# A change to a kernel

A Trainium2 kernel in Tile. Each change is traced through the code before it is run; then its result is given, and at the end why.

## The inputs

From the reference program:

~~~python
D_MODEL = 1024
BATCH = 1
SEQ = 256
DEPTH = 2
N_MIXERS = 2
HEAD_DIM = 64
N_HEADS = D_MODEL // HEAD_DIM
N_RWKV = (DEPTH + 1) // 2
N_MOBA = DEPTH // 2
DECAY_LORA = max(32, int(round(1.8 * D_MODEL ** 0.5 / 32)) * 32)
AAA_LORA = max(32, int(round(1.8 * D_MODEL ** 0.5 / 32)) * 32)
GATE_LORA = max(32, int(round(0.6 * D_MODEL ** 0.8 / 32)) * 32)
GN_EPS = HEAD_DIM * 1e-5
MOBA_BLOCK = 256
MOBA_TOPK = 3
Q_CHUNK = 128
ROPE_THETA = 10000.0
D_FF = -(-8 * D_MODEL // (3 * 256)) * 256
ALPHA = (2 * DEPTH) ** 0.25
BETA = (8 * DEPTH) ** -0.25
LN_EPS = 1e-5
kernel_name = 'rwkv7_moba_deepnorm_hybrid'
_drawn_inputs = setup_inputs
def setup_inputs(seed: int = 0) -> dict:
    key = jax.random.key(seed)
    ks = iter(jax.random.split(key, 32))
    C, H, N, F = D_MODEL, N_HEADS, HEAD_DIM, D_FF
    nrm = lambda shape, s: jax.random.normal(next(ks), shape, jnp.float32) * s
    return {
        'x': nrm((BATCH, SEQ, C), 1.0),
        'rwkv_mu': jax.random.uniform(next(ks), (N_RWKV, 6, C), jnp.float32),
        'rwkv_w_rkv': nrm((N_RWKV, 3, C, C), C ** -0.5),
        'rwkv_w0': jax.random.uniform(next(ks), (N_RWKV, C), jnp.float32, -5.0, 0.5),
        'rwkv_w1': nrm((N_RWKV, C, DECAY_LORA), C ** -0.5),
        'rwkv_w2': nrm((N_RWKV, DECAY_LORA, C), 0.5 * DECAY_LORA ** -0.5),
        'rwkv_a0': nrm((N_RWKV, C), 0.1),
        'rwkv_a1': nrm((N_RWKV, C, AAA_LORA), C ** -0.5),
        'rwkv_a2': nrm((N_RWKV, AAA_LORA, C), 0.5 * AAA_LORA ** -0.5),
        'rwkv_g1': nrm((N_RWKV, C, GATE_LORA), C ** -0.5),
        'rwkv_g2': nrm((N_RWKV, GATE_LORA, C), GATE_LORA ** -0.5),
        'rwkv_k_k': 0.85 + nrm((N_RWKV, C), 0.05),
        'rwkv_k_a': 1.0 + nrm((N_RWKV, C), 0.05),
        'rwkv_r_k': nrm((N_RWKV, H, N), 0.1),
        'rwkv_gn_g': 1.0 + nrm((N_RWKV, C), 0.05),
        'rwkv_gn_b': nrm((N_RWKV, C), 0.02),
        'rwkv_w_o': nrm((N_RWKV, C, C), BETA * C ** -0.5),
        'moba_w_qkv': nrm((N_MOBA, C, 3 * C), C ** -0.5),
        'moba_w_o': nrm((N_MOBA, C, C), BETA * C ** -0.5),
        'ffn_w_in': nrm((DEPTH, C, 2 * F), C ** -0.5),
        'ffn_w_down': nrm((DEPTH, F, C), BETA * F ** -0.5),
        'ln_mix_g': 1.0 + nrm((DEPTH, C), 0.05),
        'ln_mix_b': nrm((DEPTH, C), 0.02),
        'ln_ffn_g': 1.0 + nrm((DEPTH, C), 0.05),
        'ln_ffn_b': nrm((DEPTH, C), 0.02),
    }
def setup_inputs(seed=0):
    import zlib
    import numpy as np
    out = dict(_drawn_inputs(seed))
    spreads = {}
    factors = {'rwkv_w1': 8.0,
     'rwkv_w2': 8.0,
     'rwkv_a0': 6.288,
     'rwkv_k_k': 8.0,
     'rwkv_k_a': 5.326,
     'rwkv_gn_g': 6.049,
     'rwkv_gn_b': 8.0}
    for name, (base, spread) in spreads.items():
        noise = np.random.default_rng([zlib.crc32(name.encode()), seed]).standard_normal(out[name].shape)
        drawn = base * np.exp(spread * noise) if base else spread * noise
        out[name] = __import__('jax').numpy.asarray(drawn.astype(out[name].dtype))
    for name, factor in factors.items():
        out[name] = (out[name] * factor).astype(out[name].dtype)
    return out
~~~

## The kernel

This version passes the check below. Parts that the changes do not touch are left out, as marked.

~~~python
import math
from contextlib import ExitStack
import concourse.bass as bass
import concourse.tile as tile
from concourse import mybir
from concourse._compat import with_exitstack
F32 = mybir.dt.float32
F32R = mybir.dt.float32r
AF = mybir.ActivationFunctionType
ALU = mybir.AluOpType
AX = mybir.AxisListType
PSUM = bass.MemoryType.PSUM
D = 1024
T = 256
H = 16
HD = 64
KT = D // 128
FF = 2816
NJ = FF // 128
C = 64
NC = T // C
ALPHA = 4.0 ** 0.25
LN_EPS = 1e-5
GN_EPS = HD * 1e-5
DEC = math.exp(-0.5)
# ... lines 26 to 35 stand in the diff
MARGIN = 0.9
# ... lines 37 to 43 stand in the diff
SPLITR = True
LATE = 0.93
FENCE = True
GQ = -1
# ... lines 48 to 55 stand in the diff
BON = 'pool'
BONW = 'g'
ORDERED = False
PL = {'wo0': [0, 1, 2, 3, 4, 5, 6, 7, 8, 9, 10, 11], 'qkv': [0, 1, 2, 3, 4, 5, 6, 7], 'wo1': [4, 5, 6, 7], 'v': [0, 1, 2, 3, 4, 5, 6, 7], 'in1': [2, 3]}
LD = {}
MIXV = 'dve'
MIXG = 'pool'
def LEADS(specs):
    res, n = {}, {}
    for i, x in enumerate(specs):
        k = n[x[0]] = n.get(x[0], -1) + 1
        if x[0] in LD:
            a, b, c = LD[x[0]]
            if a <= k < b:
                res[i] = c
    return res
def POOLED(specs):
    res, n = set(), {}
    for i, x in enumerate(specs):
        k = n[x[0]] = n.get(x[0], -1) + 1
        if k in PL.get(x[0], ()):
            res.add(i)
    return res
MU, W0, A0, KK, KA, RK, GNG, GNB = 0, 48, 56, 64, 72, 80, 88, 96
ORDER = mybir.DependencyInfo(mybir.DependencyClass.NoSync, mybir.DependencyReason.DATA)
class Stream:
    def __init__(self, engines, wp, slot, specs, I, gates):
# ... lines 83 to 85 left out
        self.wp, self.slot, self.specs, self.I, self.gates = wp, slot, specs, I, gates
        self.nl = self.nu = 0
        self.raw, self.sp, self.freed, self.done, self.ring = {}, {}, {}, {}, []
        self.split = [Event() for _ in specs]
        self.used = [Event() for _ in range(len(specs) + 1)]
    def load(self, upto):
        while self.nl < len(self.specs) and (self.nl < upto or self.specs[self.nl][1] == "native"):
            i = self.nl
            name, kind, a, b, rows, src = self.specs[i]
            if kind == "native":
                raw = self.slot([1024], f"nat{i}")
            else:
                raw = self.wp.tile([128, 1024], F32, tag="raw", name=f"raw{i}", bufs=RAW)
# ... lines 99 to 106 left out
    def run(self):
        for i, (name, kind, a, b, rows, src) in enumerate(self.specs):
# ... lines 109 to 119 left out
            hl = []
            for t in ("hi", "lo")[:1 if kind in ("stack", "cast") else 2]:
                if kind in ("keep", "cast"):
                    x = self.slot([1024], f"{t}{i}", F32R)
                else:
                    x = self.wp.tile([128, 1024], F32R, tag=t, name=f"{t}{i}", bufs=SPL)
                hl.append(x[:rows, :a * b].rearrange("p (a b) -> p a b", a=a))
# ... lines 127 to 248 left out
class Engine:
    def __init__(self, tc, eng, name, clk):
        self.tc, self.eng, self.name, self.clk, self.last, self.held = tc, eng, name, clk, None, None
    def __getattr__(self, op):
        f = getattr(self.eng, op)
        def call(*args, **kw):
            ins = f(*args, **kw).ins
            self.clk.charge(self.name, op, args, kw)
            if op != "dma_start":
                held = self.last if self.clk.ordered else self.held
                if held is not None:
# ... lines 260 to 268 left out
class Issue:
    def __init__(self, clk):
        self.clk, self.now, self.parts, self.n = clk, 0.0, [], 0
    def add(self, rank, gen, thin=False):
        self.parts.append([rank, self.n, 0.0, gen, self.clk.floor, thin])
        self.n += 1
    def reach(self, ev, *aps):
        ev.t = max(self.now, self.clk.ready(*aps))
# ... lines 277 to 283 left out
    def when(self, y):
# ... lines 285 to 290 left out
        return self.clk.ready(*(y if isinstance(y, (tuple, list)) else (y,)))
    def run(self):
        while self.parts:
            self.now = max(self.now, self.clk.free.get("PE", 0.0))
            known = [(t, p) for t, p in ((self.when(p[2]), p) for p in self.parts) if t is not None]
            self.now = max(self.now, min(t for t, _ in known))
            ready = [(t, p) for t, p in known if t <= self.now]
            low = self.clk.low(self.now)
            t, part = min(ready, key=lambda x: (low and x[1][5], x[1][0], x[1][1]))
            part[4] = self.clk.floor = max(part[4], t)
            try:
                part[2] = next(part[3])
# ... lines 303 to 308 stand in the diff
    def s2(name, key, cb, kind="split"):
        for q in range(4):
            specs.append((name, kind, 2, 512, 128, a[key][cb * 4 + q]))
    def ffn(i):
        for n in range(2 * FIRST):
            specs.append((f"in{i}", "split", 4, 256, 128, a[f"w_if{i}"][n]))
# ... lines 315 to 323 stand in the diff
        if p == W2AT:
            for n in range(2):
                specs.append(("w2", "keep", 1, 1024, 128, a["w_2"][n]))
        if p == SELAT:
            specs.append(("sel", "cast", KT, 128, 48, a["selT"]))
    for p in range(KT):
        s1("r", "w_r", p)
# ... lines 331 to 340 left out
    for n, cb in enumerate((0, 2, 4, 1, 3, 5)):
        s2("qkv", "w_qkv", cb, "keep" if n == 0 else "split")
    for q in range(4):
        for cb in range(2):
# ... lines 345 to 348 left out
def trunk(ctx, tc, a, out):
# ... lines 350 to 353 left out
    const = ctx.enter_context(tc.tile_pool(name="const", bufs=1))
    wp = ctx.enter_context(tc.tile_pool(name="wp", bufs=2))
    sm = ctx.enter_context(tc.tile_pool(name="sm", bufs=2))
    tp = ctx.enter_context(tc.tile_pool(name="tp", bufs=NSLOT))
    pp = ctx.enter_context(tc.tile_pool(name="pp", bufs=8, space=PSUM))
    l0 = ctx.enter_context(ExitStack())
    early = ctx.enter_context(ExitStack())
    ep = early.enter_context(tc.tile_pool(name="ep", bufs=8))
    uid = [0]
    def nm(s):
        uid[0] += 1
        return f"{s}{uid[0]}"
    def bank(name):
        return pp.tile([128, 512], F32, tag="ps", name=nm(name))
    def slot(shape, name, dtype=F32):
        return tp.tile([128] + shape, dtype, tag="t4", name=nm(name))
    def early_slot(shape, name, dtype=F32):
        return ep.tile([128] + shape, dtype, tag="e4", name=nm(name))
    def half_slot(name, dtype=F32):
        return sm.tile([128, 2, T], dtype, tag="w2", name=nm(name), bufs=6)
    I = Issue(clk)
    E = {}
    def ev(name):
        return E.setdefault(name, Event())
    W = Stream((sync, act, dve, pool), wp, slot, weight_specs(a), I, {"wo0": ev(GW), **({"qkv": ev(f"hs0{NJ - 1 - GQ}")} if GQ >= 0 else {})})
    for i in range(2):
        at = [n for n, x in enumerate(W.specs) if x[0] == f"in{i}"][0]
        nxt = [n for n in range(at + 2 * FIRST, len(W.specs)) if W.specs[n][1] == "split"]
        for n in range(2 * FIRST):
            W.hold[nxt[n]] = ev(f"held{i}{n}")
    def mm(ps, lhsT, rhs, start, stop, **kw):
        pe.matmul(ps, lhsT, rhs, start=start, stop=stop, **kw)
    def tr(ps, src):
        pe.transpose(ps, src, ident)
    def table(fn, after):
        t = sm.tile([128, 1], F32, tag="tbl", name=nm("tbl"))
        act.activation(t, after, fn, bias=eps_ln, scale=0.0)
# ... lines 391 to 406 left out
    w1a1 = slot([KT, 128], "w1a1")
# ... lines 408 to 414 left out
    dve.tensor_scalar(ommu, vec[:, 0:48], -1.0, 1.0, ALU.mult, ALU.add)
    omka = const.tile([128, 8], F32, name="omka")
    dve.tensor_scalar(omka, vec[:, KA:KA + 8], -1.0, 1.0, ALU.mult, ALU.add)
    selrk = const.tile([128, KT, 2], F32, name="selrk")
    def pieces(new=slot):
        return [(new([4, T], "xhi", F32R), new([4, T], "xlo", F32R)) for _ in range(2)]
    def split(hi, lo, src, done=None, eng=dve):
        yield src
        act.copy(out=hi, in_=src)
        yield hi
        eng.tensor_tensor(lo, src, hi.bitcast(F32), ALU.subtract)
        if done is not None:
# ... lines 427 to 434 left out
    def c4(x):
        return x.rearrange("p a (c t) -> p a c t", c=NC)
# ... lines 437 to 440 left out
    def mm_s1(ps, w, xs, name=None):
        n = 0
        for k in range(KT):
            if name is not None and k % 2 == 0:
                yield ev(f"{name}{k // 2}")
            xh, xl = xs[k // 4]
            for ww, xx in ((w[0], xh), (w[1], xh), (w[0], xl)):
                mm(ps, ww[:, k, :], xx[:, k % 4, :], start=(n == 0), stop=(n == 3 * KT - 1))
# ... lines 449 to 451 left out
    def mm_s2(ps, w, xs, k0, half, first, last):
        n = 0
        for kk in range(2):
            xh, xl = xs[(k0 + kk) // 4]
            k = (k0 + kk) % 4
            for ww, xx in ((w[0], xh), (w[1], xh), (w[0], xl)):
                mm(ps, xx[:, k, TOK[half]], ww[:, kk, :], start=(first and n == 0), stop=(last and n == 5))
                n += 1
    def load_gb(g_, b_):
        res = []
        for src in (g_, b_):
            t = slot([D], "gb")
            act.dma_start(t, bass.AP(tensor=src.tensor, offset=src.offset, ap=[[0, 128], [1, D]]))
            res.append(t)
        return res
    def turn(src, q, name):
        ps = bank(name)
        for k in range(4):
            tr(ps[:, k * 128:(k + 1) * 128], src[:, (q * 4 + k) * 128:(q * 4 + k + 1) * 128])
        return ps.rearrange("p (k t) -> p k t", k=4)
    def layer_norm(hps, x, gb, cuts, done):
# ... lines 473 to 479 stand in the diff
        mv = sm.tile([128, 2], F32, tag="lnmv", name=nm("lnmv"))
        dve.bn_aggr(mv, st[:, :len(cuts), :])
        rs = sm.tile([128, 1], F32, tag="lnrs", name=nm("lnrs"))
        yield mv
        act.activation(rs, mv[:, 1:2], AF.Sqrt, bias=eps_ln, scale=1.0)
        dve.scalar_tensor_tensor(x[:, :512], x[:, :512], mv[:, 0:1], g[:, :512], ALU.subtract, ALU.mult)
        yield rs
        dve.reciprocal(rs, rs)
        for cb in range(2):
            sl = slice(cb * 512, cb * 512 + 512)
            if cb == 1:
                dve.scalar_tensor_tensor(x[:, sl], x[:, sl], mv[:, 0:1], g[:, sl], ALU.subtract, ALU.mult)
            dve.scalar_tensor_tensor(x[:, sl], x[:, sl], rs, b[:, sl], ALU.mult, ALU.add)
            done(cb)
            yield 0.0
    def norm_and_turn(ev_in, hps, x, gb, xs, half, done, cuts):
        yield ev_in
        fin = count(2, lambda: I.reach(done, xs[0][1][:, :, TOK[half]], xs[1][1][:, :, TOK[half]]))
        def turned(q):
            def part():
                yield x[:, q * 512:(q + 1) * 512]
                v = turn(x, q, "tr")
                I.add(1, split(xs[q][0][:, :, TOK[half]], xs[q][1][:, :, TOK[half]], v, done=fin))
            I.add(1, part())
        yield from layer_norm(hps, x, gb, cuts, turned)
    mixed = {}
    xx = [slot([4, T], "xx") for _ in range(2)]
    def shifts():
        for u in range(4):
            q, o = u // 2, (u % 2) * 2
            yield xT[q][:, o:o + 2, :]
            pool.tensor_tensor(xx[q][:, o:o + 2, :], xT[q][:, o:o + 2, 0:T], xT[q][:, o:o + 2, 1:T + 1], ALU.subtract)
    raws = {}
    def mix(rank, name, n, new=None, first=False, eng=dve):
        xs = mixed[name] = pieces(new) if new is not None else [slot([4, T], "mix") for _ in range(2)]
        left = count(4, lambda: I.reach(ev(name), *(p for x in xs for p in (x if new is not None else (x,)))))
        def fin(u):
            I.reach(ev(f"{name}{u}"), *(x[:, (u % 2) * 2:(u % 2) * 2 + 2, :] for x in (xs[u // 2] if new is not None else xs[u // 2:u // 2 + 1])))
            left()
        def part(u):
            q, o = u // 2, (u % 2) * 2
            m = half_slot("mx") if new is not None else xs[q][:, o:o + 2, :]
            mus = [vec[:, MU + n * 8 + u * 2 + k:MU + n * 8 + u * 2 + k + 1] for k in range(2)]
            x0, x1, d = xT[q][:, o:o + 2, 0:T], xT[q][:, o:o + 2, 1:T + 1], xx[q][:, o:o + 2, :]
            yield x1
            if first:
                for k in range(2):
                    i = n * 8 + u * 2 + k
                    act.activation(m[:, k, :], x1[:, k, :], AF.Copy, scale=ommu[:, i:i + 1])
                yield m
                for k in range(2):
                    dve.scalar_tensor_tensor(m[:, k, :], x0[:, k, :], mus[k], m[:, k, :], ALU.mult, ALU.add)
            else:
                yield ev("xx")
                if eng is dve:
                    yield I.idle("DVE")
                if eng is pool:
                    i = MU + n * 8 + u * 2
                    pool.tensor_tensor(m, d, vec[:, i:i + 2, None].to_broadcast([128, 2, T]), ALU.mult)
                    pool.tensor_tensor(m, m, x1, ALU.add)
                else:
                    for k in range(2):
                        dve.scalar_tensor_tensor(m[:, k, :], d[:, k, :], mus[k], x1[:, k, :], ALU.mult, ALU.add)
# ... lines 543 to 545 left out
            if new is not None:
# ... lines 547 to 561 left out
        ps = bank("lora")[:, :T]
# ... lines 563 to 594 left out
        hi, lo = (x[:, 0, :] for x in lora2[n])
# ... lines 596 to 619 left out
    AR = [slot([2, NC, 2, C], "AR") for _ in range(4)]
# ... lines 621 to 632 left out
        for hf in range(2):
# ... lines 634 to 647 left out
        ps = bank("rnT")
        pool.tensor_tensor(rnT, scanm[:48], scanm[:48], ALU.subtract)
        yield ev("w22")
        for hf in range(2):
            tr(ps[:16, TOK[hf]], rn[:, hf * 16:hf * 16 + 16])
        yield ps[:16, :T]
        act.copy(out=rnT[:16], in_=ps[:16, :T])
# ... lines 655 to 657 left out
    def weigh(u):
# ... lines 659 to 663 left out
        for j in range(2):
            p = u * 2 + j
            on("ka").tensor_scalar(w[:, j, :], av[g][:, o + j, :], vec[:, KA + p:KA + p + 1], omka[:, p:p + 1],
                              ALU.mult, ALU.add)
        for j, x in enumerate(ksrc[u]):
            js = slice(0, 2) if len(ksrc[u]) == 1 else j
            dve.tensor_tensor(kg[g][:, o:o + 2, :][:, js], x, w[:, js], ALU.mult)
# ... lines 671 to 673 left out
        for hp in range(2):
            r = HALF[hp]
            on(f"kb{hp}").tensor_tensor(KB[u][r, :, :, hp, :], c4(kg[g][r, o:o + 2, :]), c4(Gi[g][r, o:o + 2, :]), ALU.mult)
        yield I.idle("DVE")
        on("av").tensor_tensor(av[g][:, o:o + 2, :], av[g][:, o:o + 2, :], Gi[g][:, o:o + 2, :], ALU.mult)
        I.reach(ev(f"kd{u}"), KB[u], av[g][:, o:o + 2, :])
    SC = SCh = None
    BKt = [slot([2, 2, NC, C], "BKt") for _ in range(4)]
    KB = [slot([2, NC, 2, C], "KB") for _ in range(4)]
    sb = const.tile([128, 2, 16], F32, name="sb")
    rk = {}
    def keys(q):
        g, o = q // 2, (q % 2) * 2
        yield ev("rn")
        rb = bank("rb")
        for j in range(2):
            mm(rb[:, j * T:(j + 1) * T], lora2[2][0][:, q * 2 + j, :], rnT, True, True)
        kk = kkr[g][:, o:o + 2, :]
        yield rb
        dve.tensor_tensor(kk, kk, a2(rb), ALU.mult)
        yield ev(f"G{g}")
        for j in range(2):
            dve.scalar_tensor_tensor(AR[q][:, j, :, 0, :], kkr[g][:, o + j, :].rearrange("p (c t) -> p c t", c=NC),
                                     -1.0, G[g][:, o + j, :, 0:C], ALU.mult, ALU.mult)
        yield ev(f"kd{q}")
        for hp in range(2):
            r = HALF[hp]
            on(f"kk{hp}").tensor_tensor(KB[q][r, :, :, 1 - hp, :], c4(kkr[g][r, o:o + 2, :]), c4(av[g][r, o:o + 2, :]), ALU.mult)
        I.reach(ev(f"kb{q}"), KB[q], AR[q][:, :, :, 0, :])
    def receptance(q, ps):
# ... lines 704 to 707 left out
        dve.tensor_tensor(AR[q][:, :, :, 1, :], c4(r), G[g][:, o:o + 2, :, 1:C + 1], ALU.mult)
        I.reach(ev(f"ar{q}"), AR[q][:, :, :, 1, :])
# ... lines 710 to 712 left out
        dve.tensor_tensor(rk[q], r, kg[g][:, o:o + 2, :], ALU.mult)
        I.reach(ev(f"rk{q}"), rk[q])
    def scores(q):
        yield ev(f"kb{q}")
        yield ev(f"ar{q}")
        yield ev("SC")
        fin = count(4, lambda: I.reach(ev(f"sc{q}"), SC[:, :, q * 2:q * 2 + 2]))
        def done(j, hp, ps):
            dve.tensor_tensor(SC[:, hp, q * 2 + j], ps.rearrange("p (c t) -> p c t", c=NC),
                              mask[:, None, :].to_broadcast([128, NC, 128]), ALU.mult)
            fin()
        for j in range(2):
            for hp in range(2):
                rs = HALF[hp]
                ps = bank("sc")
                for c in range(NC):
                    mm(ps[:, c * 128:(c + 1) * 128], KB[q][rs, j, c].rearrange("p o t -> p (o t)"),
                       AR[q][rs, j, c].rearrange("p o t -> p (o t)"), True, True)
                I.after(ps, done, j, hp, ps)
                yield 0.0
    def transposed(q):
# ... lines 734 to 745 stand in the diff
            yield ev(f"rk{q}")
            for hf in range(2):
                for j in range(2):
                    p = q * 2 + j
                    mm(ps[:, hf * 16 + p * 2:hf * 16 + p * 2 + 2], rk[q][:, j, TOK[hf]], selrk[:, p, :], True, True)
        yield ps[:, :32]
        act.copy(out=sb, in_=ps[:, :32].rearrange("p (a h) -> p a h", a=2))
# ... lines 753 to 756 left out
    def inverse():
        LT, TT, TN = slot([32, 32], "LT"), slot([32, 32], "TT"), slot([32, 32], "TN")
        tmp = sm.tile([128, 256], F32, tag="tmp", name="tmp", bufs=1)
# ... lines 760 to 762 left out
        for q in range(1, 4):
            yield ev(f"sc{q}")
# ... lines 765 to 771 left out
        for j in range(31):
            n, m = j + 1, 31 - j
            c = 0 if n <= 8 or not SPLITR else 8 if n <= 16 else 16
            for step in range(2):
                for r0, r1 in ((0, c), (c, n)) if c else ((0, n),):
                    t3 = tmp[:, r0 * m:r1 * m].rearrange("p (a b) -> p a b", a=r1 - r0)
                    if step == 0:
                        dve.tensor_tensor(t3, LT[:, j:j + 1, j + 1:].to_broadcast([128, r1 - r0, m]),
                                          TT[:, r0:r1, j:j + 1].to_broadcast([128, r1 - r0, m]), ALU.mult)
# ... lines 781 to 783 left out
        nps, tps = [bank("n1") for _ in range(2)], [bank("t21") for _ in range(2)]
        for hp in range(2):
            I.add(4, merge(hp, TN, nps, tps), True)
        for hp in range(2):
# ... lines 788 to 798 left out
    ready = count(4, lambda: I.reach(ev("T"), SC))
    def merge(hp, TN, nps, tps):
        r = 64 * (1 - hp)
        lo, hi = slice(r, r + 32), slice(r + 32, r + 64)
        parts = [(q, slice(q * 16, q * 16 + 16)) for q in range(2)]
        yield ev(f"TN{hp}")
        for q, hs in parts:
            for i in range(16):
                mm(nps[q][hi, i * 32:(i + 1) * 32], blk(hp, 0, 1)[:, q * 16 + i, :], TN[lo, q * 16 + i, :], True, True)
            I.after(nps[q][hi], lambda q, hs: act.copy(out=TN[hi, hs, :], in_=nps[q][hi].rearrange("p (h s) -> p h s", h=16)), q, hs)
        yield from fill(FILLI[hp])
        yield ev(f"back1{hp}")
        def done(q, hs):
            act.copy(out=blk(hp, 0, 1)[:, hs, :], in_=tps[q][lo].rearrange("p (h s) -> p h s", h=16))
            ready()
        for q, hs in parts:
            yield TN[hi, hs, :]
            for i in range(16):
                mm(tps[q][lo, i * 32:(i + 1) * 32], TN[hi, q * 16 + i, :], blk(hp, 1, 1)[:, q * 16 + i, :], True, True)
            I.after(tps[q][lo], done, q, hs)
        yield from fill(FILLI[2 + hp])
    vt = [slot([D], "v") for _ in range(2)]
    UV = [slot([2, KT, HD], "UV") for _ in range(NC)]
    yt = [slot([H, HD], "y") for _ in range(2)]
    filled = [0]
    def fill(n=1):
        for _ in range(n):
# ... lines 826 to 831 left out
    def recurrence():
        S, zs, sp, fins = [None, None], [None, None], [None, None], {}
        group = [(f, i, f * 4 + i, slice(i * 64, (i + 1) * 64)) for f in range(2) for i in range(4)]
        def each(f):
            for i in range(4):
                for hp in range(2):
                    yield i, f * 4 + i, slice(i * 64, (i + 1) * 64), hp, HALF[hp], HALF[1 - hp]
        def z_done(f, z):
            zs[f] = sm.tile([128, 4, HD], F32, tag="zs", name=nm("zs"))
            act.copy(out=zs[f], in_=z[:, :256].rearrange("p (h d) -> p h d", h=4))
# ... lines 842 to 853 stand in the diff
            for hp, cp in ((0, dve.tensor_copy), (1, act.copy)):
                ur = HALF[1 - hp]
                cp(out=UV[c][ur, hp, f * 4:f * 4 + 4, :], in_=u[ur, :256].rearrange("p (h d) -> p h d", h=4))
            I.reach(ev(f"u{f}"), UV[c][:, :, f * 4:f * 4 + 4, :])
        def step_u(f, c):
            yield ev(f"zs{f}")
            u = bank("u")
            for i, p, ds, hp, vr, ur in each(f):
                mm(u[ur, ds], SC[ur, hp, p, c, 0:64], zs[f][ur, i, :], True, True)
            E[f"u{f}"] = Event()
            I.after(u[:, :256], u_done, f, c, u)
        def s_done(f, c, s):
# ... lines 866 to 878 stand in the diff
            for i, p, ds, hp, vr, ur in each(f):
                mm(s[vr, ds], BKt[p // 2][:, p % 2, hp, c, :], UV[c][:, hp, p, :], True, True)
            E[f"S{f}"] = Event()
            I.after(s[:, :256], s_done, f, c, s)
        def y_done(f, c, y):
            y3 = yt[c // 2].rearrange("p (h a) d -> p a h d", a=2)
            for hp in range(2):
                act.copy(out=y3[HALF[c % 2], hp, f * 4:f * 4 + 4], in_=y[HALF[hp], :256].rearrange("p (h d) -> p h d", h=4))
            fins[f, c // 2]()
        def step_y(f, c, Sc):
# ... lines 889 to 891 left out
            y = bank("y")
            for i, p, ds, hp, vr, ur in each(f):
                if c > 0:
                    mm(y[vr, ds], AR[p // 2][vr, p % 2, c, 1, :], Sc[vr, i, :], start=True, stop=False)
                mm(y[vr, ds], SC[:, hp, p, c, 64:128], UV[c][:, hp, p, :], start=(c == 0), stop=True)
            I.after(y[:, :256], y_done, f, c, y, rank=1)
        yield ev("T")
        for hp in range(2):
            yield ev(f"back0{hp}")
        old = [None, None]
        for c in range(NC):
            for f in range(2):
                g, e = 1 - f, c - 1 + f
                if c > 0:
                    yield ev(f"S{f}")
                old_f = S[f]
# ... lines 908 to 910 left out
                if 0 <= e < NC - 1:
# ... lines 912 to 917 left out
        yield from step_y(1, NC - 1, old[1])
    gT, Q = [slot([4, T], "gT") for _ in range(2)], [slot([4, T], "Q") for _ in range(2)]
    def bonus():
        yield ev("sb")
        yield ev(BONW)
        for hf in range(2):
# ... lines 924 to 926 left out
            for f in range(2):
                hs = slice(f * 8, f * 8 + 8)
# ... lines 929 to 931 left out
                beng.tensor_tensor(v3[:, hs], v3[:, hs], sb[:, hf, hs, None].to_broadcast([128, 8, HD]), ALU.mult)
            yield ev("g")
            for q in range(2):
# ... lines 935 to 938 left out
                for k in range(4):
                    i = GNB + q * 4 + k
                    dve.scalar_tensor_tensor(Q[q][:, k, TOK[hf]], v[:, k, :], vec[:, i:i + 1], gT[q][:, k, TOK[hf]],
                                             ALU.add, ALU.mult)
                yield Q[q][:, :, TOK[hf]]
                gs, i = gT[q][:, :, TOK[hf]], GNG + q * 4
                pool.tensor_tensor(gs, gs, vec[:, i:i + 4, None].to_broadcast([128, 4, 128]), ALU.mult)
                I.reach(ev(f"Q{hf}{q}"), Q[q][:, :, TOK[hf]], gs)
# ... lines 947 to 953 left out
        for h0 in range(0, 8, 4):
# ... lines 955 to 992 left out
    def v_part(ps, w, hf, q, kks=(0, 1)):
# ... lines 994 to 999 left out
        act.copy(out=vt[hf][:, cb * 512:(cb + 1) * 512], in_=ps)
# ... lines 1001 to 1012 left out
        act.copy(out=hgs[:rows, n * 2, :], in_=x)
# ... lines 1014 to 1020 left out
        act.copy(out=gT[u // 2][:, (u % 2) * 2:(u % 2) * 2 + 2, :], in_=a2(ps))
        if u == 3:
            I.reach(ev("g"), *gT)
    def dense0():
# ... lines 1025 to 1058 left out
        scp = l0.enter_context(tc.tile_pool(name="scp", bufs=1))
        SC = scp.tile([128, 2, KT, NC, 128], F32, name="SC")
        SCh = SC.rearrange("p a h c t -> p a (h c) t")
        I.reach(ev("SC"))
        yield ev("xv")
        mix(3, "xg", 5, eng=dict(pool=pool, dve=dve)[MIXG])
        ps = [bank("v") for _ in range(2)]
# ... lines 1066 to 1070 left out
        for hf in range(2):
            I.after(ps[hf], v_done, hf, 0, ps[hf])
        yield ev("xg")
        for n, rows in enumerate((128, 96)):
            w = yield from W.get("g1")
            ps = bank("g1")
            for k in range(KT):
                mm(ps[:rows, :T], w[:, k, :], mixed["xg"][k // 4][:, k % 4, :], start=(k == 0), stop=(k == KT - 1))
# ... lines 1079 to 1084 left out
        for u in range(4):
            ps = bank("g")
            for j in range(2):
                p = u * 2 + j
                for n, (ww, xx_) in enumerate(((g2[0][0], hgs[:, 0, :]), (g2[0][1], hgs[:, 0, :]), (g2[0][0], hgs[:, 1, :]),
                                               (g2[1][0], hgs[:96, 2, :]))):
                    mm(ps[:, j * T:(j + 1) * T], ww[:, 0, p * 128:(p + 1) * 128], xx_, start=(n == 0), stop=(n == 3))
                yield 0.0
            I.after(ps, g_done, u, ps)
        ws = []
        for _ in range(4):
            ws.append((yield from W.get("v")))
        n = 0
        for hf in range(2):
            ps = bank("v")
            for q in range(4):
                for kk in range(2):
# ... lines 1102 to 1104 left out
                    v_part(ps, ws[q], hf, q, (kk,))
# ... lines 1106 to 1110 left out
        xtok = [slot([D], "xtok") for _ in range(2)]
        for hf in range(2):
            act.dma_start(xtok[hf], a["x"][0, TOK[hf], :])
        gb = load_gb(a["ln_mix_g"][0], a["ln_mix_b"][0])
        xn = pieces()
        res = [[None] * 2 for _ in range(2)]
        kept = []
        for hf in range(2):
            res[hf] = [bank("o") for _ in range(2)]
# ... lines 1120 to 1122 left out
            for cb, q in todo:
                yield ev(f"xy{hf}{q // 2}")
                if (hf, cb) == (1, 1):
                    w = kept[q]
                else:
                    w = yield from W.get("wo0")
                    if cb == 1:
# ... lines 1130 to 1140 stand in the diff
            sg = fp.tile([128, T], F32, tag="silu", name=nm("silu"))
# ... lines 1142 to 1148 stand in the diff
            if j == NJ - 1:
# ... lines 1150 to 1163 stand in the diff
            hs[j] = [x[:, j, :] for x in first]
        def hidden_half(hf, ps):
            v = ps.rearrange("p (j u c) -> p u j c", u=2, c=128)
            yield ps
            sg = sm.tile([128, FIRST, 128], F32, tag="w2", name=nm("sg"), bufs=6)
            act.activation(sg, v[:, 0], AF.Silu)
            yield sg
            dve.tensor_tensor(sg, sg, v[:, 1], ALU.mult)
            yield sg
            t = bank("ht")[:, :FIRST * 128]
            for j in range(FIRST):
                tr(t[:, j * 128:(j + 1) * 128], sg[:, j, :])
            hh, hl = (x[:, :, TOK[hf]] for x in first)
            yield from split(hh, hl, t.rearrange("p (j t) -> p j t", j=FIRST))
            if hf == 1:
                for j in range(FIRST):
                    I.reach(ev(f"hs{i}{j}"), hl)
        ws = []
        for hf in range(2):
            ps = bank("gn")[:, :FIRST * 256]
            for n in range(2 * FIRST):
                if hf == 0:
                    ws.append((yield from W.get(f"in{i}")))
# ... lines 1187 to 1190 left out
                for k in range(4):
                    xh, xl = xs[q]
                    for ww, xx in ((ws[n][0], xh), (ws[n][1], xh), (ws[n][0], xl)):
                        mm(ps[:, j * 256:(j + 1) * 256], xx[:, k, TOK[hf]], ww[:, k, :],
# ... lines 1195 to 1198 left out
                yield 0.0
            I.add(1, hidden_half(hf, ps))
        for j in range(FIRST, NJ):
            ps = bank("gu")
            for u in range(2):
                w = yield from W.get(f"in{i}")
                yield from mm_s1(ps[:, u * T:(u + 1) * T], w, xs)
# ... lines 1206 to 1226 stand in the diff
        fp = pools["fp"]
        yield ps
        v = ps.rearrange("p (h d) -> p h d", h=8)
        m = fp.tile([128, 2, 8, HD], F32, tag="ro", name=nm("ro"))
        dve.tensor_tensor(m[:, 0], v, att["cos"][:, hf, None, :].to_broadcast([128, 8, HD]), ALU.mult)
        for s in range(2):
            dve.tensor_tensor(m[:, 1, :, s * 32:(s + 1) * 32], v[:, :, (1 - s) * 32:(2 - s) * 32],
                              att["sin"][:, hf, None, s * 32:(s + 1) * 32].to_broadcast([128, 8, 32]), ALU.mult)
# ... lines 1235 to 1239 left out
        act.copy(out=dst[:, :, TOK[hf]], in_=t)
        I.reach(done, dst[:, :, TOK[hf]])
    def head(h):
        fp = pools["fp"]
        p, hp = h // 2, h % 2
        g, o, rs = p // 4, p % 4, HALF[hp]
# ... lines 1246 to 1250 left out
        ps = bank("att")
        qT, kT = att["q"][g], att["k"][g]
        mm(ps[:, 0:128], qT[rs, o, 0:128], kT[rs, o, 0:128], True, True)
        mm(ps[:, 128:384], qT[rs, o, 128:256], kT[rs, o, :], True, True)
        yield ps[:, :384]
        s = fp.tile([128, 384], F32, tag="sc", name=nm("sc"), bufs=4)
        dve.scalar_tensor_tensor(s, ps[:, :384], SCALE, att["causal"], ALU.mult, ALU.add)
        mx = sm.tile([128, 2], F32, tag="nmx", name=nm("nmx"), bufs=4)
        sums = sm.tile([128, 2], F32, tag="sums", name=nm("sums"), bufs=4)
        parts = ((0, slice(0, 128)), (1, slice(128, 384)))
        for i, sl in parts:
            dve.tensor_reduce(mx[:, i:i + 1], s[:, sl], AX.X, ALU.max, negate=True)
        yield mx
        for i, sl in parts:
            act.activation(s[:, sl], s[:, sl], AF.Exp, bias=mx[:, i:i + 1], scale=1.0, accum_out=sums[:, i:i + 1])
# ... lines 1266 to 1269 left out
        for i, sl in parts:
            dve.tensor_scalar(s[:, sl], s[:, sl], sums[:, i:i + 1], None, ALU.mult)
        yield s
        tp_ = bank("ptr")
# ... lines 1274 to 1276 left out
        pt = fp.tile([128, 384], F32, tag="pt", name=nm("pt"), bufs=4)
        act.copy(out=pt, in_=tp_[:, :384])
        yield pt
        if hp == 0:
            att[p] = bank("pv")
# ... lines 1282 to 1284 left out
        mm(po[rs, 0:256], va[0][:, h * 64:(h + 1) * 64], pt[:, 0:256], start=True, stop=False, skip_group_check=True)
        mm(po[rs, 128:256], va[1][:, h * 64:(h + 1) * 64], pt[:, 256:384], start=False, stop=True,
# ... lines 1287 to 1293 left out
    def dense1(xs, xtok):
        fp = pools["fp"]
        cs1 = fp.tile([128, 640], F32, tag="cs1", name="cs1", bufs=1)
# ... lines 1297 to 1300 left out
        gb = load_gb(a["ln_mix_g"][1], a["ln_mix_b"][1])
        att["q"], att["k"] = [slot([4, T], "qT") for _ in range(2)], [slot([4, T], "kT") for _ in range(2)]
        va = att["v"] = [slot([D], "va") for _ in range(2)]
# ... lines 1304 to 1306 left out
        def va_done(cb, ps, hf):
            act.copy(out=va[hf][:, cb * 512:(cb + 1) * 512], in_=ps)
# ... lines 1309 to 1316 left out
        for n, cb in enumerate((0, 2, 4, 1, 3, 5)):
            ps = [bank("qkv") for _ in range(2)]
            if n == 0:
                ws = []
                for _ in range(4):
                    ws.append((yield from W.get("qkv")))
                for hf in range(2):
                    yield ev(f"x2{hf}")
                    for q in range(4):
                        mm_s2(ps[hf], ws[q], xs, q * 2, hf, q == 0, q == 3)
# ... lines 1327 to 1337 left out
        res = [[bank("o") for _ in range(2)] for _ in range(2)]
        ws = {}
        def out_part(hf, q, cb):
            mm_s2(res[hf][cb], ws[q, cb], ats, q * 2, hf, q == 0, q == 3)
        for q in range(4):
            for p in (2 * q, 2 * q + 1):
                yield ev(f"ats{p}")
            for cb in range(2):
                ws[q, cb] = yield from W.get("wo1")
                for hf in range(2 if q < HELD else 1):
                    out_part(hf, q, cb)
# ... lines 1349 to 1355 stand in the diff
                        out_part(hf, q, cb)
                        yield 0.0
            I.reach(ev(f"h1{hf}"), *res[hf])
        return xn
    pools = {}
    def dense():
        xs, xtok = yield from dense0()
        clk.ordered = False
        l0.close()
        pools["fp"] = ctx.enter_context(tc.tile_pool(name="fp", bufs=2))
# ... lines 1366 to 1382 stand in the diff
        yield from shifts()
        I.reach(ev("xx"), *xx)
        mix(2, "xr", 0, early_slot, eng=dict(pool=pool, dve=dve)[MIXR])
        yield ev("xr")
        for p in range(KT):
            pool.tensor_scalar(selrk[:, p, :], sel2, vec[:, RK + p:RK + p + 1], None, ALU.mult)
# ... lines 1389 to 1405 left out
    for hf in range(2):
# ... lines 1407 to 1413 left out
def _constants():
# ... lines 1415 to 1421 left out
    scan = np.broadcast_to((np.arange(T) % C != 0).astype(f), (128, T))
# ... lines 1423 to 1478 left out
~~~

## The check

Each version is built for the chip and then run in the instruction-level simulator with its race detector on. The run must end, and the outputs must be finite and agree with the reference within bounds. A version can fail by a data race, a semaphore race, a deadlock, NaN or inf, wrong values, a read of memory that it has not written, or a refusal by the build. The simulator fills memory that was never written with NaN and refuses most reads of bytes that still belong to an earlier tile. Tile gives a tile its slot at its first write; tiles of one tag take their slots in the order in which the code first writes them, while other ready work may be reordered; a deadlock over slots is found when the kernel is built. The race detector takes semaphore waits and drains, with what follows from them, as order. Queue order serves between TensorE's matmuls and transposes, except in the row-tile case below; on another engine it does not order a compute instruction's write after an earlier compute instruction's read, whatever the distance. It also counts as data races, when nothing orders them, two engines on one PSUM bank and 32-partition quadrant, reads included; two matmuls from different row tiles of one tiling mode into one bank and quadrant; and two Pool instructions in which different Q7 cores both read or both write the same 16 partitions, the cores being counted from each operand's start partition. A wait on an engine's compute instruction covers its earlier compute instructions. Most reads of SBUF or PSUM bytes last written under another tensor's name are refused, padding included.

## Change 1, to the kernel above

~~~diff
--- before.py
+++ after.py
@@ -26,10 +26,11 @@
 SCALE = HD ** -0.5
 HALF = (slice(0, 64), slice(64, 128))
 TOK = (slice(0, 128), slice(128, 256))
-NSLOT = 25
+NSLOT = 24
+AZW = "T"
 RAW, SPL = 3, 4
 FIRST = 2
-TAIL = 4
+TAIL = (4, 5)
 AHEAD = 0.2
 INFLIGHT = 3
 TICK, WARM = 10.24 / 3, 3060
@@ -37,7 +38,7 @@
 FILLS = (2, 2, 2, 2, 1, 1, 1, 1)
 FILLI = (0, 0, 0, 0)
 FREE = 8
-LAG = 2
+LAG = 4
 KPS = 4
 W2AT = 1
 SELAT = 5
@@ -48,8 +49,10 @@
 GW = "T"
 HELD = 0
 RING = True
-CUTS = (tuple(slice(*x) for x in ((0, 512), (512, 1024))), tuple(slice(*x) for x in ((0, 512), (512, 1024))),
-        tuple(slice(*x) for x in ((512, 1024), (0, 512))))
+WIDE = (slice(0, 512), slice(512, 1024))
+NARROW = (slice(0, 512), slice(512, 768), slice(768, 1024))
+LAST = ((WIDE, WIDE), (WIDE, NARROW))
+OUTS = (1, 1)
 OFF = ('ka', 'kb1', 'xxv')
 MIXR = 'dve'
 MIXA = "dve"
@@ -303,6 +306,7 @@
             except StopIteration:
                 self.parts.remove(part)
 def weight_specs(a):
+    assert FIRST <= LAG <= min(TAIL)
     specs = []
     def s1(name, key, idx, kind="split", cols=128):
         specs.append((name, kind, KT, cols, 128, a[key][idx]))
@@ -315,9 +319,9 @@
         for j in range(FIRST, NJ):
             for u in range(2):
                 s1(f"in{i}", f"w_in{i}", (j - FIRST) * 2 + u)
-            if LAG <= j < NJ - TAIL + LAG:
+            if LAG <= j < NJ - TAIL[i] + LAG:
                 specs.append((f"down{i}", "split", 1, 1024, 128, a[f"w_dn{i}"][j - LAG]))
-        for j in range(NJ - TAIL, NJ):
+        for j in range(NJ - TAIL[i], NJ):
             specs.append((f"down{i}", "keep", 1, 1024, 128, a[f"w_dn{i}"][j]))
     for p in range(KT):
         s1("k", "w_k", p, "native" if p < 2 else "split")
@@ -473,7 +477,7 @@
         g, b = gb
         st = sm.tile([128, 3, 6], F32, tag="lnst", name=nm("lnst"))
         for n, sl in enumerate(cuts):
-            h = hps[sl.start // 512][:, sl.start % 512:sl.start % 512 + sl.stop - sl.start]
+            h = hps[n][:, :sl.stop - sl.start]
             yield h
             dve.scalar_tensor_tensor(x[:, sl], x[:, sl], ALPHA, h, ALU.mult, ALU.add)
             dve.bn_stats(st[:, n, :], x[:, sl])
@@ -734,12 +738,26 @@
         yield ev(f"sc{q}")
         def done(j, ps):
             act.copy(out=BKt[q][:, j].rearrange("p a c t -> p c a t"), in_=ps.rearrange("p (c a t) -> p c a t", c=NC, a=2))
+        I.add(6, stacked(q))
         for j in range(2):
             ps = bank("bkt")
             for c in range(NC):
                 tr(ps[:, c * 128:(c + 1) * 128], KB[q][:, j, c].rearrange("p o t -> p (o t)"))
             I.after(ps, done, j, ps)
             yield 0.0
+    AZ = {}
+    def stacked(q):
+        yield ev(f"sc{q}")
+        yield BKt[q]
+        yield ev(AZW)
+        AZ[q] = slot([2, 2, NC, C], "AZ")
+        for hp in range(2):
+            vr, ur = HALF[hp], HALF[1 - hp]
+            act.copy(out=AZ[q][vr, :, hp, 1:], in_=SC[vr, hp, q * 2:q * 2 + 2, 1:, 0:64])
+            yield AZ[q][vr, :, hp, 1:]
+            pool.tensor_copy(out=AZ[q][ur, :, hp, 1:], in_=AR[q][vr, :, 1:, 0, :])
+            yield AZ[q][ur, :, hp, 1:]
+        I.reach(ev(f"AZ{q}"), AZ[q][:, :, :, 1:])
     def bonus_sums():
         ps = bank("bonus")
         for q in range(4):
@@ -842,12 +860,14 @@
             I.reach(ev(f"zs{f}"), zs[f])
         def step_z(f, c):
             if c > 0:
-                yield S[f]
+                yield ev(f"AZ{2 * f + 1}")
+                yield UV[c][:, :, f * 4:f * 4 + 4, :]
             z = bank("z")
             for i, p, ds, hp, vr, ur in each(f):
-                mm(z[ur, ds], SC[vr, hp, p, c, 0:64], UV[c][vr, hp, p, :], start=True, stop=(c == 0))
-                if c > 0:
-                    mm(z[ur, ds], AR[p // 2][vr, p % 2, c, 0, :], S[f][vr, i, :], start=False, stop=True)
+                if c == 0:
+                    mm(z[ur, ds], SC[vr, hp, p, c, 0:64], UV[c][vr, hp, p, :], True, True)
+                else:
+                    mm(z[ur, ds], AZ[p // 2][:, p % 2, hp, c, :], UV[c][:, hp, p, :], True, True)
             E[f"zs{f}"] = Event()
             I.after(z[:, :256], z_done, f, z)
         def u_done(f, c, u):
@@ -866,13 +886,15 @@
             Sn = sm.tile([128, 4, HD], F32, tag=f"S{f}", name=nm("S"))
             sv = s[:, :256].rearrange("p (a d) -> p a d", a=4)
             gc = GC[:, f * 4:f * 4 + 4, c:c + 1].to_broadcast([128, 4, HD])
-            if c == 0:
-                dve.tensor_tensor(Sn, sv, gc, ALU.mult)
-            else:
+            if c > 0:
                 dve.tensor_tensor(Sn, sv, S[f], ALU.add)
-                dve.tensor_tensor(Sn, Sn, gc, ALU.mult)
+                sv = Sn
+            for hp in range(2):
+                vr, ur = HALF[hp], HALF[1 - hp]
+                dve.tensor_tensor(UV[c + 1][ur, hp, f * 4:f * 4 + 4, :], sv[vr], gc[vr], ALU.mult)
+            (dve if c == 0 else pool).tensor_tensor(Sn, sv, gc, ALU.mult)
             S[f] = Sn
-            I.reach(ev(f"S{f}"), Sn)
+            I.reach(ev(f"S{f}"), UV[c + 1][:, :, f * 4:f * 4 + 4, :])
         def step_s(f, c):
             yield ev(f"u{f}")
             s = bank("s")
@@ -1130,11 +1152,11 @@
                         kept.append(w)
                 mm_s2(res[hf][cb], w, xs0, q * 2, hf, q == 0, q == 3)
                 yield 0.0
-            I.add(1, norm_and_turn(ev(f"h0{hf}"), res[hf], xtok[hf], gb, xn, hf, ev(f"x1{hf}"), CUTS[1] if hf == 0 else CUTS[2]))
+            I.add(1, norm_and_turn(ev(f"h0{hf}"), res[hf][::1 - 2 * hf], xtok[hf], gb, xn, hf, ev(f"x1{hf}"), WIDE[::1 - 2 * hf]))
             I.reach(ev(f"h0{hf}"), *res[hf])
         return xn, xtok
     def ffn(i, xs, evs, finish):
-        hs, acc = {}, [[None] * 2 for _ in range(2)]
+        hs, acc = {}, [None] * 2
         fp = pools["fp"]
         def hidden(j, ps):
             yield ps
@@ -1142,7 +1164,7 @@
             act.activation(sg, ps[:, 0:T], AF.Silu)
             yield sg
             dve.tensor_tensor(sg, sg, ps[:, T:2 * T], ALU.mult)
-            hh, hl = (fp.tile([128, T], F32R, tag=t, name=nm(t), bufs=max(TAIL, LAG + 1) + 1) for t in ("hh", "hl"))
+            hh, hl = (fp.tile([128, T], F32R, tag=t, name=nm(t), bufs=max(*TAIL, LAG + 1) + 1) for t in ("hh", "hl"))
             yield from split(hh, hl, sg)
             hs[j] = (hh, hl)
             I.reach(ev(f"hs{i}{j}"), hl)
@@ -1150,14 +1172,14 @@
                 act.fence()
                 dve.fence()
                 table(AF.Sqrt, hh.bitcast(F32)[:, 0:1])
-        def down(j, w, hf, cuts=(slice(0, 512), slice(512, 1024))):
+        def down(j, w, hf, cuts=None):
             hh, hl = hs[j]
             n = 0
             for ww, xx in ((w[0], hh), (w[1], hh), (w[0], hl)):
-                for sl in cuts:
-                    c0 = sl.start % 512
-                    mm(acc[hf][sl.start // 512][:, c0:c0 + sl.stop - sl.start], xx[:, TOK[hf]], ww[:, 0, sl],
-                       start=(j == 0 and n == 0), stop=(j == NJ - 1 and n == 2))
+                for c, sl in enumerate(LAST[i][hf]):
+                    if cuts is None or c in cuts:
+                        mm(acc[hf][c][:, :sl.stop - sl.start], xx[:, TOK[hf]], ww[:, 0, sl],
+                           start=(j == 0 and n == 0), stop=(j == NJ - 1 and n == 2))
                 n += 1
         first = [slot([FIRST, T], "hf", F32R) for _ in range(2)]
         for j in range(FIRST):
@@ -1206,21 +1228,20 @@
             I.add(1, hidden(j, ps))
             if j == FIRST:
                 for hf in range(2):
-                    for cb in range(2):
-                        acc[hf][cb] = bank("acc")
-            if LAG <= j < NJ - TAIL + LAG:
+                    acc[hf] = [bank("acc") for _ in LAST[i][hf]]
+            if LAG <= j < NJ - TAIL[i] + LAG:
                 w = yield from W.get(f"down{i}")
                 yield ev(f"hs{i}{j - LAG}")
                 for hf in range(2):
                     down(j - LAG, w, hf)
         ws = []
-        for _ in range(TAIL):
+        for _ in range(TAIL[i]):
             ws.append((yield from W.get(f"down{i}")))
         for hf in range(2):
-            for sl in CUTS[0]:
-                for n in range(TAIL):
-                    yield ev(f"hs{i}{NJ - TAIL + n}")
-                    down(NJ - TAIL + n, ws[n], hf, (sl,))
+            for c in range(len(LAST[i][hf])):
+                for n in range(TAIL[i]):
+                    yield ev(f"hs{i}{NJ - TAIL[i] + n}")
+                    down(NJ - TAIL[i] + n, ws[n], hf, (c,))
             finish(hf, acc[hf])
     att = {}
     def rope(ps, dst, hf, done):
@@ -1349,7 +1370,7 @@
                     yield 0.0
         xn = pieces()
         for hf in range(2):
-            I.add(1, norm_and_turn(ev(f"h1{hf}"), res[hf], xtok[hf], gb, xn, hf, ev(f"x3{hf}"), CUTS[1]))
+            I.add(1, norm_and_turn(ev(f"h1{hf}"), res[hf], xtok[hf], gb, xn, hf, ev(f"x3{hf}"), WIDE))
             if hf == 1:
                 for cb in range(2):
                     for q in range(HELD, 4):
@@ -1366,17 +1387,18 @@
         gb = load_gb(a["ln_ffn_g"][0], a["ln_ffn_b"][0])
         xn = pieces()
         def finish0(hf, ps):
-            I.add(1, norm_and_turn(ev(f"f0{hf}"), ps, xtok[hf], gb, xn, hf, ev(f"x2{hf}"), CUTS[0]))
+            I.add(1, norm_and_turn(ev(f"f0{hf}"), ps, xtok[hf], gb, xn, hf, ev(f"x2{hf}"), LAST[0][hf]))
             I.reach(ev(f"f0{hf}"), *ps)
         yield from ffn(0, xs, [ev("x10"), ev("x11")], finish0)
         xs = yield from dense1(xn, xtok)
         gb1 = load_gb(a["ln_ffn_g"][1], a["ln_ffn_b"][1])
         def last(hf, ps):
             def store(cb):
-                for n in range(2):
-                    sl = slice(cb * 512 + n * 256, cb * 512 + n * 256 + 256)
+                for n in range(OUTS[cb]):
+                    c = 512 // OUTS[cb]
+                    sl = slice(cb * 512 + n * c, cb * 512 + n * c + c)
                     (sync, act)[n].dma_start(out[0, TOK[hf], sl], xtok[hf][:, sl])
-            yield from layer_norm(ps, xtok[hf], gb1, CUTS[0], store)
+            yield from layer_norm(ps, xtok[hf], gb1, LAST[1][hf], store)
         yield from ffn(1, xs, [ev("x30"), ev("x31")], lambda hf, ps: I.add(1, last(hf, ps)))
     def start():
         mix(0, "xk", 2, early_slot, True)
~~~

### Trace

1. Hunks in order.
 - NSLOT goes from 25 to 24, `AZW = "T"` appears, TAIL becomes (4, 5), and LAG goes from 2 to 4.
 - CUTS gives way to WIDE, NARROW, LAST and OUTS, and an assert is added.
 - `weight_specs` uses `TAIL[i]`.
 - `layer_norm` indexes `hps[n]`.
 - `transposed` adds a part `stacked(q)`, which fills AZ (tag t4).
 - `step_z` does one K=128 matmul per head for c > 0.
 - `s_done` writes the state into `UV[c + 1]` and moves a multiply to Pool.
 - The `norm_and_turn` calls pass new cuts.
 - The ffn accumulators become one bank per cut, the bufs of hh/hl change, and the tail loop goes over cut indices.
 - `store` uses OUTS.

2. Assert: 2 <= 4 <= min(4, 5) = 4 holds. Are specs and gets still the same sequence?
 - ffn 0: `LAG <= j < NJ - TAIL[i] + LAG` gives 4 <= j < 22, so downs 0 to 17, then keeps 18 to 21.
 - ffn 1: 4 <= j < 21, so downs 0 to 16 at j = 4 to 20, then keeps 17 to 21, five of them.
 - The kernel loop uses the same expressions and `range(TAIL[i])`. All 22 rows are used once, so the orders match.

3. hh/hl bufs: `max(*TAIL, LAG + 1) + 1` = max(4, 5, 5) + 1 = 6, where before it was max(4, 3) + 1 = 5. At step j, down(j-4) reads while j-4 to j are live, five tiles, and a sixth serves j+1. The tail of ffn 1 holds 17 to 21, also five. Down 0 and 1 read `first`. No cycle. In bytes, one more hh and one more hl add 2 KiB per partition, while one t4 slot fewer removes 4 KiB; the total falls.

4. PSUM. ffn 1: acc[0] has 2 banks and acc[1] has 3, so 5 of the 8 `ps` banks. They are first written at j = 4, in down(0). The three left serve `gu`, freed by the silu and multiply in `hidden`, which need no acc bank. In the tail no further bank is asked for, because `last` turns nothing. ffn 0 keeps 4. Does a start flag clear a neighbour? The Trainium skill's PSUM page says the first matmul clears bits over its whole 2 KiB bank and quadrants; here each cut c has its own bank and is written from column 0, so no second group shares it. Start comes at j == 0, n == 0 for each c, stop at j == 21, n == 2. In the tail with `cuts=(c,)` each bank gets all of n = 0, 1, 2.

5. `layer_norm` reads `hps[n][:, :sl.stop - sl.start]`. dense0 hf = 0: res[0] with WIDE, n = 0 to columns 0:512. hf = 1: `res[hf][::-1]` with `WIDE[::-1]`, so n = 0 is bank cb = 1 with 512:1024, as the removed third CUTS entry named. ffn 1 hf = 1: NARROW widths 512, 256, 256 match the bank order. `st` is [128, 3, 6] and three entries are written and aggregated. Do unequal chunks skew the statistics? Six values per bn_stats entry leave room for counts; the Trainium skill does not say. This stays a small doubt.

6. `store`: OUTS = (1, 1), c = 512, n = 0, one `sync` DMA of 512 columns per cb; both halves of the row are covered.

7. AZ shapes. `AZ[q][vr, :, hp, 1:]` is [64, 2, 3, 64]; `SC[vr, hp, q*2:q*2+2, 1:, 0:64]` is [64, 2, 3, 64]; `AR[q][vr, :, 1:, 0, :]` is [64, 2, 3, 64]. Four quarter writes (two hp, two halves) cover all 128 rows for chunks 1 to 3. Chunk 0 stays unwritten; `step_z` reads AZ only when c > 0. No unwritten bytes reach the array.

8. Is AZ the same mathematics? Before: SC[vr]·UV[vr] + AR[vr]·S[vr]. Now one contraction over 128 rows: rows vr carry SC with V, rows ur carry AR with UV[c][ur]. `s_done(c-1)` puts `sv[vr] * gc[vr]` into `UV[c][ur, hp, f*4:f*4+4]`, with sv = s + S for c > 0 and the raw s for c = 0. That is the new state, moved from vr to ur, with the key index in the same order as AR[vr] copied to ur. Outputs are z[ur, ds] as before. The values agree.

9. Is UV[c][ur] overwritten before it is used? `u_done(f, c)` writes the same rows with u, but u depends on zs, which depends on z, which reads the state; Tile orders the write after the PE read. `step_s` and `step_y` read UV[c] only for u, after `ev u{f}` or later. Index bound: `step_s` runs for e < NC - 1, so c <= 2 and UV[3] is the last. z of c = 0 reads only vr rows.

10. Is AZ[2f] covered when `step_z` yields only on `AZ{2f+1}`? `stacked` parts have rank 6 in both cases and are added in q order by `transposed`. After "T" every waiting one is ready and the earlier number wins ties. If AZ[2f] was emitted, Tile itself makes the matmul wait. An overtaking on the BKt or copy yields could only bite if AZ[2f]'s writes were not yet emitted; the simulated clock leaves little room for this, since q = 2f is served first at each tie.

11. Do the engines accept the operands? Pool: `tensor_copy` SBUF to SBUF. Pool `tensor_tensor(Sn, sv, gc)` only for c > 0, where sv = Sn in SBUF; c = 0, where sv is PSUM, stays on dve, so the rule that Pool has no PSUM path is kept. DVE inputs sv[vr] and gc[vr] start in the same quadrant, which is what the skill's VectorE page asks for against the hang. The outputs start at partition 0 or 64.

12. Pool cores: AZ's copies write 64 rows from start 64 or 0, cores 0 to 3 each time, on disjoint bytes. The in-place Sn multiply reads bytes DVE wrote and waits for it; DVE's two UV multiplies read Sn earlier, so the Pool write is a WAR between engines that Tile orders. `step_y` reads Sc through the tile, not through `ev S{f}`, so Pool's write is waited on too.

13. Slots with 24: after "T", AR 4, BKt 4, UV 4, vt 2, yt 2, gT 2, Q 2, AZ 4 alone make 24, with no pieces counted. KB, LT, TT and TN end by that point or soon after. Could later t4 tiles (kept wo0 weights, xtok, pieces) be first written before AZ and then wait on the recurrence? The wo0 specs and the Stream's split lines are left out. The load gate is also "T". vt and Q release as `bonus` and the normalisation pass. The tight fit leaves a possible cycle, not shown by printed lines.

14. Weighing: all value and index checks close. The riskiest new access is the read of UV[c][ur] as state, closed by `s_done` writing exactly those rows, with `u_done` ordered behind z. The residue is the slot order under 24 slots, which would show as a deadlock at build. The forecast is a pass.

Verdict before the run: it passes the check (chance of passing: 73 in 100).

### Result

The version passed the check.

## Why change 1 passed

A near version deadlocked:

~~~text
DeadlockException: Deadlock detected!
Tile TN60_165 (needed by I-1425, InstStreamTranspose from kernel.py::256) is waiting for a slot of tag 't4' of pool 'tp' (bufs=24); all of that tag's slots are held by AR19_119, AR20_120, AR21_121, AR22_122, AZ167_1343, AZ168_1345, AZ169_1347, AZ170_1349, BKt23_125, BKt24_126, BKt25_127, BKt26_128, TT59_164, UV33_136, UV34_137, UV35_138, UV36_139, gT39_142, v31_134, v32_135, xhi122_868, xhi124_870, xlo123_869, xlo125_871.
Tile hi31_1516 (needed by I-1591, InstTensorCopy from kernel.py::256) is waiting for a slot of tag 'hi' of pool 'wp' (bufs=4); all of that tag's slots are held by hi27_1298, hi28_1321, hi29_1351, hi30_1440.
[cut]
~~~

From that version to this one (the hunks that bear on the fault; 13 others are left out):

~~~diff
--- before.py
+++ after.py
@@ -28,8 +28,8 @@
 TOK = (slice(0, 128), slice(128, 256))
 NSLOT = 24
-AZW = "hg1"
+AZW = "T"
 RAW, SPL = 3, 4
 FIRST = 2
-TAIL = 5
+TAIL = (4, 5)
 AHEAD = 0.2
 INFLIGHT = 3
~~~

The riskiest place is when the four AZ tiles take t4 slots. Rule (statement and message): a tile takes its slot at its first write, and tiles of one tag are first written in code order; AZ has four, of 24.

`AZW = "T"` with `yield ev(AZW)` puts those writes after "T". That event is reached by `ready`, counted in `merge`, whose matmuls read `TN`. So every AZ first write follows TN's, and TN cannot wait on AZ.

The near version has the same NSLOT but `AZW = "hg1"`. Its message lists 24 holders: AR 4, AZ 4, BKt 4, TT 1, UV 4, gT 1, v 2, xhi and xlo 4. TN60_165, needed by I-1425, waits for a slot. AZ's only printed matmul reader is `step_z`, in `recurrence`, which starts with `yield ev("T")`, and "T" needs TN: a cycle. The second line, hi31_1516 at I-1591, is likely a consequence or a second arm through pieces still held; the cut message does not say. The other printed difference, TAIL, concerns the ffn; its `keep` weights also take t4 slots, but none is among the holders named. The 13 hunks left out cannot be judged here. A run with only AZW changed: not run.

On a chip. No chip run of this version is shown, and a pass in the simulator leaves that open.

The trace in hindsight. The forecast was right. No step's conclusion is shown to be false. The recounts hold: step 2's downs 0 to 17 and 0 to 16, step 3's six buffers, step 4's five banks, step 13's sum of 24.

The deciding step is 13, but it asked only whether later t4 tiles block AZ. The printed risk is the reverse, AZ taking slots before TN, closed by `AZW = "T"`; no step traced "T" back through `merge` to TN.

Step 9's limit on `step_s` rests on a body left out after `if 0 <= e < NC - 1`. Its "only for u" is loose: `UV[c][:, hp, p, :]` takes the V rows too, which leaves its conclusion. Step 10's "leaves little room" is a guess. Step 12 compares the AZ copies only with one another: the 128-row Sn multiply puts cores 4 to 7 on partitions 64 to 127, where a copy puts cores 0 to 3, and the check's rule speaks of partitions, not of disjoint bytes; the pass settles this, for the simulator. For the simulator, the pass settles step 5's unequal chunks, step 10's order and step 13's possible cycle.

To carry over. When a change adds tiles to a shared slot tag with an exact count of slots, trace the event that gates their first write and check that it lies after the first write of every tile of that tag that their readers depend on.
